# A change to a kernel

A Trainium2 kernel in raw Bass. Each change is traced through the code before it is run; then its result is given, and at the end why.

## The inputs

From the reference program:

~~~python
D_MODEL = 1024
BATCH = 1
SEQ = 1024
DEPTH = 1
DEC_BATCH = 1
DEC_SEQ = 256
PAST_LEN = 128
D_MIX = D_MODEL
D_CONV = D_MIX // 2
D_FOURIER = D_MIX - D_CONV
CONV_HEADS = 8
FOURIER_GROUPS = 8
FOURIER_GROUP_DIM = D_FOURIER // FOURIER_GROUPS
CONV_WIDTH = 3
CONV_PAD = (CONV_WIDTH - 1) // 2
D_IN = 3 * D_CONV + D_FOURIER
N_EXPERTS = 16
CAPACITY_FACTOR = 2
D_FF = 2816
EPS = 1e-6
kernel_name = "hybrid_conv_fourier_ec_encoder"
_drawn_inputs = setup_inputs
def setup_inputs(seed: int = 0) -> dict:
    key = jax.random.key(seed)
    ks = jax.random.split(key, 16)
    f32 = jnp.float32
    nrm = lambda k, shape, scale: jax.random.normal(k, shape, f32) * scale
    gain = lambda k, shape: 1.0 + 0.02 * jax.random.normal(k, shape, f32)
    return {
        "x_prompt": jax.random.normal(ks[0], (BATCH, SEQ, D_MODEL), f32),
        "x_sample": jax.random.normal(ks[1], (DEC_BATCH, DEC_SEQ, D_MODEL), f32),
        "norm_mix": gain(ks[2], (DEPTH, D_MODEL)),
        "w_in": nrm(ks[3], (DEPTH, D_MODEL, D_IN), D_MODEL ** -0.5),
        "conv_w": nrm(ks[4], (DEPTH, CONV_WIDTH, D_CONV), CONV_WIDTH ** -0.5),
        "g_conv": gain(ks[5], (DEPTH, D_CONV)),
        "g_fourier": gain(ks[6], (DEPTH, D_FOURIER)),
        "w_out": nrm(ks[7], (DEPTH, D_MIX, D_MODEL), D_MIX ** -0.5),
        "norm_ffn": gain(ks[8], (DEPTH, D_MODEL)),
        "w_router": nrm(ks[9], (DEPTH, D_MODEL, N_EXPERTS), D_MODEL ** -0.5),
        "w_gate": nrm(ks[10], (DEPTH, N_EXPERTS, D_MODEL, D_FF), D_MODEL ** -0.5),
        "w_up": nrm(ks[11], (DEPTH, N_EXPERTS, D_MODEL, D_FF), D_MODEL ** -0.5),
        "w_down": nrm(ks[12], (DEPTH, N_EXPERTS, D_FF, D_MODEL), D_FF ** -0.5),
        "norm_final": gain(ks[13], (D_MODEL,)),
    }
def setup_inputs(seed=0):
    import zlib
    import numpy as np
    out = dict(_drawn_inputs(seed))
    spreads = {}
    factors = {'g_conv': 4.461, 'g_fourier': 4.509, 'norm_ffn': 5.091, 'norm_final': 2.739}
    for name, (base, spread) in spreads.items():
        noise = np.random.default_rng([zlib.crc32(name.encode()), seed]).standard_normal(out[name].shape)
        drawn = base * np.exp(spread * noise) if base else spread * noise
        out[name] = __import__('jax').numpy.asarray(drawn.astype(out[name].dtype))
    for name, factor in factors.items():
        out[name] = (out[name] * factor).astype(out[name].dtype)
    return out
~~~

## The kernel

This version passes the check below. Parts that the changes do not touch are left out, as marked.

~~~python
from contextlib import ExitStack
import concourse.bass as bass
import numpy as np
from concourse import mybir
F32 = mybir.dt.float32
F32R = mybir.dt.float32r
U32 = mybir.dt.uint32
ALU = mybir.AluOpType
ACT = mybir.ActivationFunctionType
AX_X = mybir.AxisListType.X
P = 128
D = 1024
SEQ, DEC = 1024, 256
T = SEQ + DEC
# ... lines 15 to 19 left out
E = 16
F = 2816
FB = F // P
HID = 4 * P
NC = F // HID + 1
INS = 4 * NC - 2
CAP, CAPS = 2 * SEQ // E, 2 * DEC // E
C = CAP + CAPS
UNITS = INS + FB // 2
FW = 2 * P
KH = KD // 2
LASTS = [1 + 4 * c for c in range(NC)]
BATCH = ((0, 1), (2, 3), (4, 5))
NB = len(BATCH)
DOWNS = (INS + 6, UNITS - 1)
ENDS = [LASTS[b[-1]] for b in BATCH] + list(DOWNS)
LAST_ENDS = ENDS[:NB] + [INS + 4, UNITS - 1]
TURNS = [min(n for n in range(len(ENDS)) if ENDS[n] > LASTS[c]) for c in range(NC)]
SAMPLE = NC + len(DOWNS)
UNIT = 2 * D
QS = P // CAPS
DQ = D // QS
RAW = 11
SPL = 3
EPS = 1e-6
HE = SEQ // 4 + 2
HO = SEQ // 4
SE = DEC // 4 + 2
SO = DEC // 4
LARGE = 2 * HE + 2 * HO
SMALL = 2 * SE + 2 * SO
HB = SEQ // 4 // P
BIG = HB * LARGE + HE
FOLDS = 7
AB_T = T
HALF = SEQ // 2
FX = 7
ROWS_STOP = {1: (0, 1, 2)}
SQUARES = {8: 0, 10: 1, 12: 2}
ROWS_UNIT = {INS + 1: (3,), INS + 2: (4,), INS + 3: (5,), INS + 6: (6,), INS + 7: (7, 8), INS + 8: (9,)}
GROUPS = ((0, 4), (4, 8), (8, TILES))
HOME = (0, 1, 2, 0, 1, 2, 3, 4, 5, 6)
STORE = (0, 1, 2, 0, 1, 2, 0, 0, 3, 3)
EARLY = 3
IDLE = {7: 0, 8: 20, RAW + 1: 0}
PROJ = 4 * JH
PT = SEQ // P
SBLK = 3 * JH
RING = 3
ENDS0 = [RAW - 2] + ENDS[1:]
PIECE = (((0, 0, P), (1, 0, P), (2, 0, 2 * P)), ((3, P, P), (4, 0, P), (5, 0, P), (6, P, P)), ((7, P, P), (8, 0, 2 * P)), ((9, 0, 2 * P),))
PIECES = len(PIECE)
WIDE = [sum(w for _, _, w in p) for p in PIECE]
WAVE = (((0, P, 2 * P), (3 * P, 4 * P)), ((5 * P, 6 * P), (7 * P, 8 * P)))
WAVE_S = 9 * P
WAVES_AT = (0, 2, 3)
def slot_of(i):
    return (i + RAW - EARLY) % RAW
def build(nc, x, norm_mix, w_in, conv_w, g_conv, g_fourier, w_out, norm_ffn, w_router, w_gate, w_up, w_down,
          norm_final, dft_d, dft_s, out):
    acc = nc.dram_tensor("acc_dram", (T, D), F32).ap()
    xn_d = nc.dram_tensor("xn_dram", (T, D), F32).ap()
    x_t = x.rearrange("(t p) d -> t p d", p=P)
    acc_q = acc.rearrange("t (q d) -> (t q) d", q=QS)
    acc_t = acc.rearrange("(t p) d -> t p d", p=P)
    xn_t = xn_d.rearrange("(t p) d -> t p d", p=P)
    xn_q = xn_d.rearrange("t (q d) -> (t q) d", q=QS)
    out_t = out.rearrange("(t p) d -> t p d", p=P)
    out_q = out.rearrange("t (q d) -> (t q) d", q=QS)
    win_v = w_in[0].rearrange("(k p) e -> p k e", p=P)
    wout_v = w_out[0].rearrange("(k p) d -> k p d", p=P)
    gate_v = w_gate[0].rearrange("e (k p) f -> e p k f", p=P)
    up_v = w_up[0].rearrange("e (k p) f -> e p k f", p=P)
    down_v = w_down[0].rearrange("e (b p) d -> e p b d", p=P)
    with ExitStack() as ctx:
        base = 16512
        def at(name, offset, shape, dt=F32):
            return nc.alloc_sbuf_tensor_at(name, shape, dt, offset=base + offset)
        def sem(name):
            return ctx.enter_context(nc.semaphore(name))
        KB = 1024
# ... lines 101 to 121 left out
        hTs = [at(f"hTs{n}", o * KB + 256, [P, KH, DEC]) for n, o in enumerate((193, 202))]
        piece = [at(f"piece{n}", (181 + 4 * n) * KB, [P, KD, P]) for n in range(RING)]
        us = [at(f"us{n}", o * KB + 256, [P, DEC]) for n, o in enumerate((197, 198, 200))]
        tcs = at("tcs", 199 * KB + 256, [P, DEC])
        sqs = at("sqs", 201 * KB + 256, [P, DEC])
        vs = at("vs", 117 * KB, [P, DEC + 2])
        qcs = at("qcs", 118 * KB + 256, [P, DEC])
        sums = at("sums", 198 * KB + 256, [P, SEQ])
        fold = at("fold", 90 * KB, [P, T])
        tmp = at("tmp", 195 * KB + 512, [P, T // 2])
        tab_h = at("tab_h", 80 * KB, [P, BIG], F32R)
        tab_l = at("tab_l", 164 * KB, [P, BIG], F32R)
        tsm = at("tsm", 190 * KB + 512, [P, 2, SMALL], F32R)
        qcp = at("qcp", 192 * KB + 768, [P, HE + HO + SE + SO])
        qf = at("qf", 164 * KB, [P, T])
        sqf = at("sqf", 169 * KB, [P, T])
        woc_h = at("woc_h", 100 * KB, [P, JH, D], F32R)
        woc_l = [at(f"woc_l{k}", (164 + 4 * k) * KB, [P, D], F32R) for k in range(JH)]
        woc_raw = at("woc_raw", 164 * KB, [P, JH, D])
        wof_raw = [at(f"wof_raw{k}", o * KB, [P, D]) for k, o in enumerate((148, 156, 48, 36))]
        wof_h = at("wof_h", 0, [P, JH, D], F32R)
        wof_l = [at(f"wof_l{k}", o * KB, [P, D], F32R) for k, o in enumerate((40, 44, 48, 36))]
        ysh = [at(f"ysh{n}", o * KB, [P, KD, P], F32R) for n, o in enumerate((140, 20))]
        ysl = [at(f"ysl{n}", o * KB, [P, KD, P], F32R) for n, o in enumerate((144, 16))]
        xr = [at(f"xr{n}", o * KB, [P, D]) for n, o in enumerate((52, 64))]
        xn = at("xn", 56 * KB, [P, 2, D])
        xnT = [at(f"xnT{n}", o * KB, [P, KD, P]) for n, o in enumerate((24, 28, 32, 76, 91, 95))]
        gffn = at("gffn", 68 * KB, [P, D])
        x1t = at("x1t", 160 * KB, [P, D])
        lgT = [at(f"lgT{n}", o * KB, [P, P]) for n, o in enumerate((75, 104))]
        aff = at("aff", 72 * KB, [P, 3, TILES, E])
        A0 = at("A0", 149 * KB, [E, HALF])
        A1 = at("A1", 151 * KB, [E, HALF])
        v0 = at("v0", 153 * KB, [E, CAP])
        v1 = at("v1", 153 * KB + 512, [E, CAP])
        i0 = at("i0", 154 * KB, [E, CAP], U32)
        i1 = at("i1", 154 * KB + 512, [E, CAP], U32)
        i0f = at("i0f", 155 * KB, [E, CAP])
        i1f = at("i1f", 155 * KB + 512, [E, CAP])
        keep = at("keep", 156 * KB, [E, CAP])
# ... lines 162 to 175 stand in the diff
        g = at("g", 48 * KB, [P, FB * GB], F32R)
        gs = at("gs", 72 * KB, [P, FB, CAPS])
        xT = at("xT", 76 * KB, [P, 2, KD, P], F32R)
        xTs = at("xTs", 84 * KB, [P, KD, CAPS])
        xg = at("xg", 86 * KB, [P, D])
        xgs = at("xgs", 90 * KB, [P, DQ])
        yP = at("yP", 94 * KB, [P, D])
        yS = at("yS", 98 * KB, [P, DQ])
        pv = at("pv", 110 * KB, [P, 3, HID])
        sv = at("sv", 108 * KB, [P, HID])
        svs = at("svs", 205 * KB, [P, 2, P])
        pvs = at("pvs", 75 * KB, [P, 2, P])
        fx = [at(f"fx{n}", o * KB, [P, D]) for n, o in enumerate((86, 90, 94, 86, 90, 94, 181, 185, 189, 193))]
        gfinq = at("gfinq", 98 * KB, [P, DQ])
        accP = at("accP", 99 * KB, [P, D])
        accS = at("accS", 103 * KB, [P, DQ])
        fj = at("fj", 99 * KB, [P, D])
        gfin = at("gfin", 104 * KB, [P, D])
        same = at("same", 206 * KB, [P, P])
        M0 = 116 * KB + 256
        M1 = 206 * KB + 512
        ident = at("ident", M1, [P, P])
        gmix = at("gmix", M1 + 512, [P, KD])
        gm2 = at("gm2", M1 + 544, [P, KD])
        cw = at("cw", M1 + 576, [P, 3, JH])
        ones = at("ones", M1 + 640, [P, 2])
        eps = at("eps", M1 + 1312, [P, 1])
        rt2 = at("rt2", M1 + 1344, [P, 2])
        ss = at("ss", M1 + 672, [P, 4])
        rr = at("rr", M1 + 704, [P, 4])
        rn = at("rn", M1 + 736, [P, 2, TILES])
        rm = at("rm", M1 + 832, [P, 2, TILES])
        idxT = at("idxT", M1 + 928, [P, 48], U32)
        gateT = at("gateT", M1 + 1120, [P, 48])
        wr = at("wr", 74 * KB, [P, KD, CAPS])
        gidx = at("gidx", M0, [P, 2], U32)
        sidx = at("sidx", M0 + 32, [P, 2], U32)
# ... lines 213 to 220 left out
        qidxT = at("qidxT", M0 + 384, [P, E], U32)
        ps = ctx.enter_context(nc.psum_tensor("ps", [P, 8, 512], F32))
        psf = ps[:, :, :].rearrange("p b n -> p (b n)")
        def bank(b, n=1):
# ... lines 225 to 290 left out
        lg_ps = sem("lg_ps")
# ... lines 292 to 301 left out
        lists_ps = sem("lists_ps")
        listed = sem("listed")
# ... lines 304 to 307 left out
        raw_in = [sem(f"raw_in{s}") for s in range(RAW)]
        sh_ok = sem("sh_ok")
# ... lines 310 to 347 left out
        frt_ok = sem("frt_ok")
        fr_ok = sem("fr_ok")
        fo_ok = sem("fo_ok")
        def turned_home(t):
            return t % 4 if t < PT else t - PT + 4
        def sample_ops(j):
            return 2 + (5 + 6 * (j - 1) if j else 0)
        def first_block(c):
            return 4 * c - 2 if c else 0
        def blocks(c):
            return 4 if c else 2
        def first_unit(c):
            return LASTS[c - 1] + 1 if c else 0
        def chunk_of(i):
            return (i + 2) // 4
        def up_bank(c):
            if c == 0:
                return bank(3)[:, 0:FW]
            return bank((0, 4)[c % 2])
        def gate_bank(c):
            if c == 0:
                return bank(3)[:, FW:2 * FW]
            return bank((1, 5)[c % 2])
        def turned(c):
            return bank((3, 7)[c % 2])[:, 0:blocks(c) * P].rearrange("p (b n) -> p b n", b=blocks(c))
        def turned_s(b):
            return bank(3 if b == NB - 1 else 6)
        def batch_blocks(b):
            first = first_block(BATCH[b][0])
            return first, sum(blocks(c) for c in BATCH[b])
        def three(eng, o, a_h, a_l, b_h, b_l, first, last):
            eng.matmul(o, a_h, b_h, start=first, stop=False, skip_group_check=True)
# ... lines 380 to 386 stand in the diff
            def load_win(n):
                if n < JH:
                    col = 3 * DH + n * P
                else:
                    j, q = divmod(n - JH, 3)
                    col = (1, 2, 0)[q] * DH + j * P
                sp.dma_start(win_raw[:, n % 2, :, :], win_v[:, :, col:col + P]).then_inc(win_in[n % 2], 16)
            for t in range(2):
                sp.dma_start(xt[:, t, :], x_t[t]).then_inc(raw_in[t], 16)
            sp.dma_start(gmix[:, :], norm_mix[0].rearrange("(k p) -> p k", p=P), allow_slow_non_contiguous=True).then_inc(gmix_in, 16)
            load_win(0)
            for t in range(2, 5):
                sp.dma_start(xt[:, t, :], x_t[t]).then_inc(raw_in[t], 16)
            load_win(1)
            for t in range(5, TILES):
                sp.dma_start(xt[:, t, :], x_t[t]).then_inc(raw_in[t], 16)
            sp.dma_start(gm2[:, 0:JH], g_conv[0].rearrange("(k p) -> p k", p=P), allow_slow_non_contiguous=True).then_inc(const_in, 16)
            sp.dma_start(gm2[:, JH:KD], g_fourier[0].rearrange("(k p) -> p k", p=P), allow_slow_non_contiguous=True).then_inc(const_in, 16)
            for i in range(3):
                sp.dma_start(cw[:, i, :], conv_w[0, i].rearrange("(k p) -> p k", p=P), allow_slow_non_contiguous=True).then_inc(const_in, 16)
            for n in range(2, PROJ):
                sp.wait_ge(winl_ok, n - 1)
                load_win(n)
                if n == 12:
                    sp.wait_ge(nrm_ps, 1)
                    for k in range(JH):
                        sp.dma_start(woc_raw[:, k, :], wout_v[k]).then_inc(woc_in, 16)
            def load_piece(m):
                j, q = divmod(m, 3)
                col = (1, 2, 0)[q] * DH + j * P
                sp.dma_start(piece[m % RING][:, :, :], win_v[:, :, col:col + P]).then_inc(piece_in[m % RING], 16)
            sp.wait_ge(u_done, PROJ - 1)
# ... lines 419 to 426 left out
            def load_unit(e, i):
                if i < INS:
                    c = chunk_of(i)
                    w, kn = blocks(c) * P, KD // blocks(c)
                    fs = slice(first_block(c) * P, first_block(c) * P + w)
                    r = i - first_unit(c)
                    ks = slice(r * kn, (r + 1) * kn)
                    dst = unit_at(e, i).rearrange("p (k f) -> p k f", k=kn)
                    sp.dma_start(dst[:, :, 0:w], up_v[e, :, ks, fs]).then_inc(raw_in[slot_of(i)], 16)
                    sp.dma_start(dst[:, :, w:2 * w], gate_v[e, :, ks, fs]).then_inc(raw_in[slot_of(i)], 16)
                else:
                    j = i - INS
                    src = down_v[e, :, 2 * j:2 * j + 2, :]
                    dst = raw[:, slot_of(i), :].rearrange("p (b d) -> p b d", b=2)
                    sp.dma_start(dst, src).then_inc(raw_in[slot_of(i)], 16)
# ... lines 442 to 457 left out
            for m in range(RING, SBLK):
                sp.wait_ge(u_done, PROJ + 1 + m - RING + 1)
                load_piece(m)
            sp.wait_ge(u_done, PROJ + 1 + SBLK)
            load_unit(0, 0)
            load_unit(0, 1)
            sp.wait_ge(nrm_ps, 3)
            sp.wait_ge(ysl_ok, 2 * PT + 2)
            for i in range(2, 5):
                load_unit(0, i)
            sp.wait_ge(oc_done, PT + 1)
            load_unit(0, 5)
            load_unit(0, 6)
            sp.wait_ge(routed, 1)
            load_unit(0, 7)
            sp.wait_ge(x2_ok, PT + 2)
            sp.dma_start(acc_t[PT], xr[0][:, :]).then_inc(acc_out[0], 16)
            sp.wait_ge(x1_ok, TILES + 1)
            sp.wait_ge(oc_done, PT + 2)
            load_unit(0, 8)
            load_unit(0, 9)
            load_unit(0, 10)
            sp.wait_ge(xn_ok, PT + 3)
            sp.dma_start(xn_t[PT], xn[:, 0, :]).then_inc(xn_out[0], 16)
            sp.wait_ge(x2_ok, PT + 3)
            sp.dma_start(acc_t[PT + 1], xr[1][:, :]).then_inc(acc_out[1], 16)
            sp.wait_ge(xn_ok, PT + 4)
            sp.dma_start(xn_t[PT + 1], xn[:, 1, :]).then_inc(xn_out[1], 16)
            def released(i):
                if i < INS:
                    return chunk_of(i) + 1
# ... lines 489 to 495 stand in the diff
                for i in range(UNITS):
                    if i < RAW:
                        sp.wait_ge(pe_s, e * SAMPLE + (released(i - RAW + UNITS) - SAMPLE))
                    else:
                        sp.wait_ge(pe_s, e * SAMPLE + released(i - RAW))
                    load_unit(e, i)
            for s in range(4):
                sp.wait_ge(f_out[s], 16 * STORE.count(s))
            sp.wait_ge(z_out, 32)
        @block.gpsimd
        def _(pool):
            for s, n in ((of_done, 2), (x1_ok, 1), (x2_ok, 1), (xn_ok, 2), (nT_ps, 2),
                         (acc_out[0], 16), (acc_out[1], 16), (xn_out[0], 16), (xn_out[1], 16),
                         (yS_ok, 1)):
                pool.sem_inc(s, n)
            pool.memset(ident[:, :], 0.0).then_inc(ident_ok, 1)
            pool.memset(ones[:, :], 1.0).then_inc(ident_ok, 1)
            pool.memset(eps[:, :], EPS).then_inc(ident_ok, 1)
            pool.wait_ge(ident_ok, 3)
            pool.affine_select(out=ident[:, :], in_=ident[:, :], compare_op=ALU.not_equal, fill=1.0, base=0,
                               pattern=[[-1, P]], channel_multiplier=1).then_inc(ident_ok, 1)
            sv_ = dft_s.rearrange("h p n -> p h n")
            pool.wait_ge(xs_ok, 7)
            pool.dma_start(dd[:, :, :], dft_d.rearrange("p (h n) -> p h n", h=2)).then_inc(dd_in, 16)
            pool.dma_start(tab_h[:, :], sv_[:, 0, 0:BIG]).then_inc(tab_in, 16)
            pool.dma_start(tab_l[:, :], sv_[:, 1, 0:BIG]).then_inc(tab_in, 16)
            pool.dma_start(tsm[:, :, :], sv_[:, :, BIG:]).then_inc(tab_in, 16)
            def folds_of(j):
                H1, Q1 = SEQ // 2, SEQ // 4
                half_ = sums[:, :].rearrange("p (h s) -> p h s", h=2)
                quarter = fold[:, 0:SEQ].rearrange("p (q m) -> p q m", q=4)
# ... lines 527 to 571 left out
            pool.memset(wr[:, :, E:CAPS], 0.0).then_inc(wr_ok, 1)
# ... lines 573 to 579 left out
            pool.memset(vs[:, DEC + 1:DEC + 2], 0.0).then_inc(ps_ok, 1)
            for j in range(JH):
# ... lines 582 to 584 left out
                pool.tensor_tensor(vs[:, 1:DEC + 1], us[0][:, :], us[1][:, :], ALU.mult).then_inc(ps_ok, 1)
# ... lines 586 to 613 left out
                                        bass.IndirectOffsetOnAxis(gidx[:, 0:1], 0)).then_inc(xg_in[0], 16)
                pool.indirect_dma_start(xgs[:, :], None, xn_q,
                                        bass.IndirectOffsetOnAxis(gidx[:, 1:2], 0)).then_inc(xg_in[1], 16)
            def scatter(e, first=False):
                if not first:
                    pool.wait_ge(added[0], e * 16)
                    pool.wait_ge(added[1], e * 16)
                pool.tensor_copy(sidx[:, 0:1], idxT[:, bass.ds(e, 1)]).then_inc(cg_ok, 1)
                pool.tensor_copy(sidx[:, 1:2], qidxT[:, bass.ds(e, 1)]).then_inc(cg_ok, 1)
                pool.tensor_copy(cgate[:, 0:1], gateT[:, bass.ds(e, 1)]).then_inc(cg_ok, 1)
                pool.tensor_copy(cgate[:, 1:2], gateT[:, bass.ds(e + 32, 1)]).then_inc(cg_ok, 1)
                pool.wait_ge(cg_ok, e * 4 + 4)
                pool.wait_ge(yP_ok, e + 1)
                pool.sem_inc(lone, 1)
                pool.indirect_dma_start(acc, bass.IndirectOffsetOnAxis(sidx[:, 0:1], 0), yP[:, :], None,
                                        compute_op=ALU.add).then_inc(added[0], 16)
                pool.wait_ge(yS_ok, e + 2)
                pool.sem_inc(lone, 1)
                pool.indirect_dma_start(acc_q, bass.IndirectOffsetOnAxis(sidx[:, 1:2], 0), yS[:, :], None,
                                        compute_op=ALU.add).then_inc(added[1], 16)
            pool.wait_ge(listed, 1)
            for s in range(2):
                pool.wait_ge(xn_out[s], 16 * (PT // 2 + 1))
            pool.wait_ge(ysl_ok, 2 * PT + 4)
            pool.indirect_dma_start(xg[:, :], None, xn_d[0:SEQ, :],
                                    bass.IndirectOffsetOnAxis(idxT[:, 0:1], 0)).then_inc(xg_in[0], 16)
            pool.sem_inc(asked, 1)
            first_sum(PT + 1, 1)
            pool.wait_ge(listed, 2)
            for s in range(2):
                pool.wait_ge(xn_out[s], 16 * (TILES // 2 + 1))
                pool.wait_ge(acc_out[s], 16 * (TILES // 2 + 1))
# ... lines 646 to 652 stand in the diff
                gather(e + 1, e + 1)
                scatter(e)
            def load_rows(t):
                pool.dma_start(fx[t][:, :], acc_t[t]).then_inc(f_in[HOME[t]], 16)
            def store_rows(t):
                pool.wait_ge(fo_ok, t + 1)
                pool.dma_start(out_t[t], fx[t][:, :]).then_inc(f_out[STORE[t]], 16)
            pool.wait_ge(added[0], (E - 1) * 16)
            pool.wait_ge(added[1], (E - 1) * 16)
            pool.tensor_copy(sidx[:, 0:1], idxT[:, E - 1:E]).then_inc(cg_ok, 1)
            pool.tensor_copy(sidx[:, 1:2], qidxT[:, E - 1:E]).then_inc(cg_ok, 1)
            pool.tensor_copy(cgate[:, 0:1], gateT[:, E - 1:E]).then_inc(cg_ok, 1)
            pool.tensor_copy(cgate[:, 1:2], gateT[:, E + 31:E + 32]).then_inc(cg_ok, 1)
            pool.dma_start(gfin[:, :], norm_final.partition_broadcast(P)).then_inc(gfin_in, 16)
            for q in range(QS):
                pool.dma_start(gfinq[q * CAPS:(q + 1) * CAPS, :],
                               norm_final[q * DQ:(q + 1) * DQ].partition_broadcast(CAPS)).then_inc(gfin_in, 16)
            pool.wait_ge(xg_ps, E)
            pool.wait_ge(xgs_ps, E)
            for t in range(3):
                load_rows(t)
            pool.wait_ge(sh_ok, (E - 1) * UNITS + INS)
            for t in range(3):
                store_rows(t)
            pool.wait_ge(pe_unit, (E - 1) * UNITS + INS)
            for t in range(3, 6):
                pool.wait_ge(f_out[HOME[t]], 16)
                load_rows(t)
            pool.wait_ge(cg_ok, E * 4)
            pool.wait_ge(fs_ok, 3)
            pool.indirect_dma_start(accP[:, :], None, acc,
                                    bass.IndirectOffsetOnAxis(sidx[:, 0:1], 0)).then_inc(acc_in, 16)
# ... lines 685 to 699 left out
        def _(act):
# ... lines 701 to 734 left out
            def halves(j):
# ... lines 736 to 740 left out
                act.activation(tmp[:, SEQ // 2:T // 2], u[:, SEQ + DEC // 2:T], ACT.Copy).then_inc(tmp_ok, 1)
# ... lines 742 to 827 left out
            def turned_rows(t):
                act.wait_ge(nT_ps, t + 3)
                if 3 < t < PT:
                    act.wait_ge(lg_ps, t // 4)
                act.activation(xnT[turned_home(t)][:, :, :], bank(4 if t < PT else 6, 2).rearrange("p (k t) -> p k t", k=KD), ACT.Copy).then_inc(nT_ok, 1)
            def group_logits(n):
                act.wait_ge(lg_ps, n + 1)
# ... lines 835 to 839 left out
            def group_rows(n):
                act.wait_ge(aT_ps, n + 1)
                act.activation((A0, A1, A2)[n][:, :], bank(7)[0:E, 0:(HALF, HALF, DEC)[n]], ACT.Copy).then_inc(A_ok, 1)
# ... lines 843 to 879 left out
            def sample_copy(m):
# ... lines 881 to 884 left out
                act.activation(us[q][:, :], bank(m % 2)[:, 0:DEC], ACT.Copy).then_inc(uc_ok, 1)
            def sample_taps(j):
                act.wait_ge(ps_ok, sample_ops(j) + 1)
                for i, dst in enumerate((tcs, us[0], us[1])):
                    act.activation(dst[:, :], vs[:, i:i + DEC], ACT.Copy, scale=cw[:, i, j:j + 1]).then_inc(t_ok, 1)
# ... lines 890 to 920 left out
            def split_hi(e, i):
                act.wait_ge(raw_in[slot_of(i)], e * 80 + ((32, 64, 80)[i // RAW] + 16 * (slot_of(i) < TILES)))
                if isinstance(e, int) and e == 0 and i < SPL:
# ... lines 924 to 926 left out
                else:
                    act.wait_ge(pe_unit, e * UNITS + (i - SPL + 1))
                act.activation(spl_h[:, i % SPL, :], unit_at(e, i), ACT.Copy).then_inc(sh_ok, 1)
            def gathered_hi(n, first=0):
                act.wait_ge(xg_ps, n)
                act.activation(xT[:, 0, first:, :], bank(4, 2)[:, first * P:].rearrange("p (k c) -> p k c", k=KD - first),
                               ACT.Copy).then_inc(xTh_ok, 1)
            def gathered_quarters(n):
                act.wait_ge(xgs_ps, n)
                act.activation(xTs[:, :, :].rearrange("p (q h) c -> p h q c", q=QS),
                               bank(2)[:, 0:2 * P].rearrange("p (h q c) -> p h q c", h=2, q=QS), ACT.Copy).then_inc(xTs_ok, 1)
            def silu_p(e, c):
                act.wait_ge(pe_unit, e * UNITS + (LASTS[c] + 1))
# ... lines 940 to 954 left out
            def product_s(e, b):
                f, w = batch_blocks(b)
                act.wait_ge(sT_ok, e * NB + (b + 1))
                act.activation(gs[:, f:f + w, :], turned_s(b)[:, 0:w * CAPS].rearrange("p (b n) -> p b n", b=w),
# ... lines 959 to 971 left out
            def expert(e, last):
                first = isinstance(e, int) and e == 0
                ends = ENDS0 if first else LAST_ENDS if last else ENDS
                for i in range(UNITS):
                    if i in LASTS:
                        silu_p(e, LASTS.index(i))
                    if first and i == 1:
                        turned_rows(PT + 1)
                    if first and i == 3:
                        group_exp(2)
                    if first and i == 4:
                        group_rows(2)
                    if i == UNITS - 1 and not last:
                        act.wait_ge(pe_unit, e * UNITS + UNITS)
# ... lines 986 to 988 left out
                    if first and RAW + 1 <= n <= ends[0] + SPL:
                        pass
                    elif n < UNITS:
                        split_hi(e, n)
                    elif not last:
                        split_hi(e + 1, n - UNITS)
                    if last and i in SQUARES:
                        row_squares(SQUARES[i])
                    if first and i == 0:
                        turned_rows(PT)
                    if first and i == 2:
                        group_logits(2)
                    if first and i == ends[0]:
# ... lines 1002 to 1004 left out
                        gathered_quarters(1)
                    if i in ends:
# ... lines 1007 to 1015 left out
                        if first and b == 0:
                            split_hi(e, RAW + 1)
                        if b < NB:
                            silu_s(e, b)
                        if b == NB and not last:
                            gathered_hi(e + 2)
                            gathered_quarters(e + 2)
# ... lines 1023 to 1026 left out
                    if i == UNITS - 1 and not last:
# ... lines 1028 to 1050 left out
        def _(dve):
# ... lines 1052 to 1086 left out
            def sums_of(j):
# ... lines 1088 to 1092 left out
                H1, H2 = SEQ // 2, DEC // 2
# ... lines 1094 to 1115 left out
            def short_waves(j):
# ... lines 1117 to 1120 left out
                H = DEC // 4
                dve.tensor_tensor(ysm[:, 0:DEC // 2 + 1:2], b[:, 0:H + 1], qcp[:, o:o + H + 1], ALU.subtract).then_inc(yf_ok, 1)
                dve.tensor_tensor(ysm[:, DEC - 2:DEC // 2:-2], b[:, 1:H], qcp[:, o + 1:o + H], ALU.add).then_inc(yf_ok, 1)
                o, b = o + SE, b[:, 2 * SE:]
                dve.tensor_tensor(ysm[:, 1:DEC // 2:2], b[:, 0:H], qcp[:, o:o + H], ALU.subtract).then_inc(yf_ok, 1)
                dve.tensor_tensor(ysm[:, DEC - 1:DEC // 2:-2], b[:, 0:H], qcp[:, o:o + H], ALU.add).then_inc(yf_ok, 1)
# ... lines 1127 to 1209 left out
            def top(h, first, count):
                A, v, idx = ((A0, v0, i0), (A1, v1, i1), (A2, v2, i2))[h]
                dve.wait_ge(A_ok, h + 1)
                for r in range(first, first + count):
# ... lines 1214 to 1219 left out
                    if r < (CAP, CAP, CAPS)[h] // 8 - 1:
# ... lines 1221 to 1280 left out
            dve.wait_ge(top_ok[0], CAP // 8 * 3 - 1)
# ... lines 1282 to 1286 left out
            dve.wait_ge(top_ok[1], CAP // 8 * 3 - 1)
            back = slice(CAP - 1, None, -1)
# ... lines 1289 to 1304 left out
            def sample_lists():
                dve.wait_ge(top_ok[2], CAPS // 8 * 3 - 1)
                dve.tensor_scalar(i2f[:, :], i2[:, :], float(QS), None, ALU.mult).then_inc(cast_ok, 1)
                dve.tensor_copy(svals[:, :].rearrange("p (q c) -> p q c", q=QS),
                                v2[:, :].unsqueeze(1).broadcast_to([E, QS, CAPS])).then_inc(pick_ok, 1)
                dve.wait_ge(cast_ok, 3)
                for q in range(QS):
                    dve.tensor_scalar(qidxf[:, q * CAPS:(q + 1) * CAPS], i2f[:, :], float(QS * SEQ + q), None,
                                      ALU.add).then_inc(pick_ok, 1)
            def sample_turned():
                dve.wait_ge(lists_ps, 3)
                dve.tensor_copy(qidxT[:, :], bank(6)[:, 2 * E:3 * E]).then_inc(listed, 1)
                dve.tensor_copy(gateT[:, 32:32 + E], bank(6)[:, 3 * E:4 * E]).then_inc(routed, 1)
            def split_lo(e, i):
                dve.wait_ge(sh_ok, e * UNITS + (i + 1))
                dve.tensor_tensor(spl_l[:, (i + 2) % SPL, :], unit_at(e, i), spl_h[:, i % SPL, :].bitcast(F32),
                                  ALU.subtract).then_inc(sl_ok, 1)
            def gathered_lo(n, first=0):
                dve.wait_ge(xTh_ok, n)
                dve.tensor_tensor(xT[:, 1, first:, :], bank(4, 2)[:, first * P:].rearrange("p (k c) -> p k c", k=KD - first),
                                  xT[:, 0, first:, :].bitcast(F32), ALU.subtract).then_inc(xTl_ok, 1)
# ... lines 1326 to 1343 left out
                dve.tensor_tensor(gb[:, :, 0:P], turned(c), gb.bitcast(F32)[:, :, P:2 * P], ALU.subtract).then_inc(gl_ok, 1)
            def row_scale(t):
                if t == 0:
                    dve.wait_ge(gfin_in, 16 * (1 + QS))
                dve.wait_ge(frt_ok, t + 1)
                dve.reciprocal(frr[:, t:t + 1], fss[:, TILES + t:TILES + t + 1]).then_inc(fr_ok, 1)
                dve.wait_ge(fr_ok, t + 1)
                dve.scalar_tensor_tensor(out=fx[t][:, :], in0=fx[t][:, :], scalar=frr[:, t:t + 1], in1=gfin[:, :],
                                         op0=ALU.mult, op1=ALU.mult).then_inc(fo_ok, 1)
            def adder():
                dve.tensor_tensor(same[:, 0:CAPS], ident[:, 0:CAPS], ident[:, CAPS:2 * CAPS], ALU.add).then_inc(same_ok, 1)
                for q in range(2, QS):
                    dve.wait_ge(same_ok, q - 1)
                    dve.tensor_tensor(same[:, 0:CAPS], same[:, 0:CAPS], ident[:, q * CAPS:(q + 1) * CAPS], ALU.add).then_inc(same_ok, 1)
                dve.wait_ge(same_ok, QS - 1)
                for q in range(1, QS):
                    dve.tensor_copy(same[:, q * CAPS:(q + 1) * CAPS], same[:, 0:CAPS]).then_inc(same_ok, 1)
            def expert(e, last):
                first = isinstance(e, int) and e == 0
                ends = ENDS0 if first else LAST_ENDS if last else ENDS
                for i in range(UNITS):
                    if i in LASTS:
                        product(e, LASTS.index(i))
                    n = i + SPL
                    if first and i == 0:
                        normed(PT + 1, 1)
                    if first and i == 3:
                        group_logits(2)
                        group_shift(2)
                        group_share(2)
                    if first and i == 4:
                        top(2, 0, 2)
# ... lines 1376 to 1389 stand in the diff
                            if TURNS[c] == b:
                                product_lo(e, c)
                        if last:
                            for t in ROWS_STOP.get(b, ()):
                                row_scale(t)
                        if first and b == 0:
                            split_lo(e, RAW + 1)
                        if b < NB:
                            product_s(e, b)
                        if b == NB and not last:
                            gathered_lo(e + 2)
                    if last:
                        if i == 0:
                            adder()
                        for t in ROWS_UNIT.get(i, ()):
                            row_scale(t)
            dve.memset(pvs[:, 0, :], 0.0).then_inc(pS_ok, 1)
            dve.wait_ge(asked, 1)
            split_lo(0, 0)
            sample_sum(PT, 0)
            split_lo(0, 1)
            dve.wait_ge(xTh_half, 1)
            dve.tensor_tensor(xT[:, 1, 0:KH, :], bank(4).rearrange("p (k c) -> p k c", k=KH),
                              xT[:, 0, 0:KH, :].bitcast(F32), ALU.subtract).then_inc(xTl_half, 1)
            gathered_lo(1, KH)
            normed(PT, 0)
            sample_sum(PT + 1, 1)
            split_lo(0, 2)
            expert(0, False)
            with nc.Fori(1, E - 1, engines=(dve.engine,), hint_back_edge=True) as e:
                expert(e, False)
            expert(E - 1, True)
            for k, (ps_, rows_, gain) in enumerate(((bank(0, 2), accP, gfin), (bank(6)[:, 0:DQ], accS, gfinq))):
                if k == 0:
                    dve.wait_ge(pe_unit, E * UNITS)
# ... lines 1425 to 1436 left out
        def _(pe):
# ... lines 1438 to 1458 left out
            def project_ahead(n, t0, t1, tiles, turns):
                u = bank(3 * n, 3)
                pe.wait_ge(hTh_ok, tiles)
                for i, (w, h) in enumerate(((win_h, hT_h), (win_l, hT_h), (win_h, hT_l))):
# ... lines 1463 to 1468 left out
                    for k in range(KD):
                        last = pe.matmul(u[:, t0:t1], w[:, n, k, :], h[:, k, t0:t1], start=(k == 0 and i == 0),
                                         stop=(k == KD - 1 and i == 2), skip_group_check=True)
                        if (i, k) in turns:
                            if turns[i, k] == 2:
                                idle_turns(12, 2)
# ... lines 1475 to 1523 left out
            def idle_turns(count, at_bank=0):
                for _ in range(count):
                    pe.transpose(bank(at_bank)[:, 0:P], ident[:, :], ident[:, :])
            pe.wait_ge(ident_ok, 4)
            idle_turns(24)
            for t in range(2):
                turn_x(t)
            idle_turns(7)
# ... lines 1532 to 1534 left out
            idle_turns(12, 2)
# ... lines 1536 to 1578 left out
            def router(n):
# ... lines 1580 to 1584 left out
                for k in range(KD):
                    for t in range(a, b):
                        q = t - a
                        last = pe.matmul(bank((6, 6, 2)[n])[q * CAPS:(q + 1) * CAPS, 0:P], wr[:, k, :], xnT[turned_home(t)][:, k, :],
                                         start=k == 0, stop=k == KD - 1, skip_group_check=True)
                last.then_inc(lg_ps, 1)
# ... lines 1591 to 1617 left out
            def sample_block(m, after):
# ... lines 1619 to 1623 left out
                for k in range(KD):
                    last = pe.matmul(bank(m % 2)[:, 0:DEC], piece[m % RING][:, k, :], hTs[k // KH][:, k % KH, :],
# ... lines 1626 to 1658 left out
            def gathered(n):
                pe.wait_ge(xg_in[0], n * 16)
                for k in range(KD):
                    last = pe.transpose(bank(4, 2)[:, k * P:(k + 1) * P], xg[:, k * P:(k + 1) * P], ident[:, :])
                    if k == KH - 1 and isinstance(n, int) and n == 1:
                        last.then_inc(xg_half, 1)
                last.then_inc(xg_ps, 1)
            def gathered_quarters(n):
                pe.wait_ge(xg_in[1], n * 16)
                for h in range(2):
                    last = pe.transpose(bank(2)[:, h * P:(h + 1) * P], xgs[:, h * P:(h + 1) * P], ident[:, :])
                last.then_inc(xgs_ps, 1)
# ... lines 1671 to 1700 left out
            def sample_in(e, c, n):
                w, kn = blocks(c) * P, KD // blocks(c)
                for k in range(KD):
                    i = first_unit(c) + k // kn
                    u = unit_at(e, i)[:, (k % kn) * 2 * w:(k % kn + 1) * 2 * w]
                    for q in range(QS):
                        o = bank(2)[q * CAPS:(q + 1) * CAPS, n * FW:(n + 1) * FW]
                        if c == 0:
                            o, v_ = o[:, 0:P], u[:, q * P:(q + 1) * P]
                        else:
                            v_ = u.rearrange("p (m f) -> p m f", m=2)[:, :, q * P:(q + 1) * P]
                        last = pe.matmul(o, xTs[:, k, :], v_, start=k == 0, stop=k == KD - 1, skip_group_check=True)
                last.then_inc(pe_s, 1)
            def sample_down(e, first, end):
                for i in range(first, end + 1):
                    for b in range(2):
                        f = 2 * (i - INS) + b
                        for q in range(QS):
                            last = pe.matmul(bank(6)[q * CAPS:(q + 1) * CAPS, 0:DQ], gs[:, f, :],
                                             raw[:, slot_of(i), b * D + q * DQ:b * D + (q + 1) * DQ],
                                             start=f == 0, stop=f == FB - 1, skip_group_check=True)
                last.then_inc(pe_s, 1)
            def turn(e, c):
                pe.wait_ge(p_ok, e * NC + (c + 1))
                if c or not (isinstance(e, int) and e == 0):
                    pe.wait_ge(gl_ok, e * NC + max(c - 1, 0))
                for b in range(blocks(c)):
                    last = pe.transpose(turned(c)[:, b, :], pv[:, c % 3, b * P:(b + 1) * P], ident[:, :])
                last.then_inc(pT_ok, 1)
            def turn_s(e, b):
                pe.wait_ge(pS_ok, e * (NB + 1) + (b + 3))
                if b or not (isinstance(e, int) and e == 0):
                    pe.wait_ge(gs_ok, e * NB + b)
                o = 0
                for n, c in enumerate(BATCH[b]):
                    last = pe.transpose(turned_s(b)[:, o:o + P], pvs[:, n, :], ident[:, :])
                    o += blocks(c) * CAPS
                last.then_inc(sT_ok, 1)
            def expert(e, last_expert):
                later = not (isinstance(e, int) and e == 0)
                ends = LAST_ENDS if last_expert else ENDS if later else ENDS0
                for i in range(UNITS):
                    if not later and i in IDLE:
                        idle_turns(IDLE[i], 6 if i < RAW else 7)
                    pe.wait_ge(sl_ok, e * UNITS + (i + 1))
                    if i == 0 and not later:
                        pe.wait_ge(xTl_half, 1)
                    if i == 1 and not later:
                        pe.wait_ge(xTl_ok, 1)
                    if i == 0 and later:
                        pe.wait_ge(xTl_ok, e + 1)
                        if later:
                            pe.wait_ge(gs_ok, e * NB)
                    if i == first_unit(2) and later:
                        pe.wait_ge(yP_ok, e)
                    if i < INS:
                        prompt_in(e, i)
                    else:
                        f = 2 * (i - INS) + 1
                        pe.wait_ge(gl_ok, e * NC + (min(c for c in range(NC) if first_block(c) + blocks(c) > f) + 1))
                        prompt_down(e, i)
                    if not later:
                        if i < 2:
                            rows_turned(PT + i)
                        if i == 2:
                            router(2)
                        if i == 3:
# ... lines 1768 to 1779 stand in the diff
                    if b == 1 and later:
                        pe.wait_ge(yS_ok, e + 1)
                    if 0 < b <= NB:
                        turn_s(e, b - 1)
# ... lines 1784 to 1791 stand in the diff
                        for n, c in enumerate(BATCH[b]):
                            sample_in(e, c, n)
                    else:
                        first = INS if b == NB else ends[b - 1] + 1
                        f = 2 * (i - INS) + 1
                        pe.wait_ge(gs_ok, e * NB + (min(n for n in range(NB) if sum(batch_blocks(n)) > f) + 1))
                        sample_down(e, first, i)
            pe.wait_ge(ysl_ok, 2 * PT + 1)
            pe.wait_ge(x2_ok, PT + 1)
            half(0, 1, of_done, 2)
            pe.wait_ge(ps_ok, sample_ops(JH - 1) + 6)
            pe.wait_ge(A_ok, 2)
            norm_sums_sample()
            pe.wait_ge(ysl_ok, 2 * PT + 2)
            pe.wait_ge(nT_ok, PT)
            half(1, 1, of_done, 4)
            pe.wait_ge(oc_ok, PT + 1)
            pe.wait_ge(ysl_ok, 2 * PT + 3)
            half(0, 0, oc_done, 2, {1: lambda: list_turned(idxf, 4, 6, 0, True), 3: lambda: list_turned(vals, 5, 7, 1, True)})
            pe.wait_ge(ysl_ok, 2 * PT + 4)
            pe.wait_ge(uc_ok, JH + SBLK)
            half(1, 0, oc_done, 0, {3: turn_first})
            expert(0, False)
            with nc.Fori(1, E - 1, engines=(pe.engine,), hint_back_edge=True) as e:
                expert(e, False)
            expert(E - 1, True)
            pe.wait_ge(same_ok, 2 * QS - 2)
            pe.wait_ge(z_sq, 2)
            pe.matmul(bank(7)[:, 0:1], same[:, :], zss[:, 1:2], start=True, stop=True).then_inc(z_ps, 1)
def split12(a):
    a = a.astype(np.float32)
# ... lines 1823 to 1825 left out
def tables():
# ... lines 1827 to 1846 left out
    dft_s = np.stack(split12(np.concatenate([large, middle, along(DEC, DEC // 2)], axis=1)))
# ... lines 1848 to 1850 left out
def kernel(**inputs):
# ... lines 1852 to 1855 left out
    named = {"x": np.concatenate([np.asarray(inputs["x_prompt"]).reshape(SEQ, D), np.asarray(inputs["x_sample"]).reshape(DEC, D)])}
# ... lines 1857 to 1867 left out
    return y[0:SEQ].reshape(1, SEQ, D), y[SEQ:T].reshape(1, DEC, D)
~~~

## The check

Each version is built for the chip and then run in the instruction-level simulator with its race detector on. The run must end, and the outputs must be finite and agree with the reference within bounds. A version can fail by a data race, a semaphore race, a deadlock, NaN or inf, wrong values, a read of memory that it has not written, or a refusal by the build. The simulator fills memory that was never written with NaN and refuses most reads of bytes that still belong to an earlier tile.

## Change 1, to the kernel above

~~~diff
--- before.py
+++ after.py
@@ -162,14 +162,15 @@
         gap = at("gap", 156 * KB + 512, [E, CAP])
         vals = at("vals", 157 * KB, [E, CAP])
         idxf = at("idxf", 157 * KB + 512, [E, CAP])
-        A2 = at("A2", 100 * KB, [E, DEC])
-        v2 = at("v2", 101 * KB, [E, CAPS])
-        i2 = at("i2", 101 * KB + 128, [E, CAPS], U32)
-        i2f = at("i2f", 101 * KB + 256, [E, CAPS])
-        svals = at("svals", 102 * KB, [E, CAP])
-        qidxf = at("qidxf", 103 * KB, [E, CAP])
+        A2 = at("A2", 105 * KB, [E, DEC])
+        v2 = at("v2", 106 * KB, [E, CAPS])
+        i2 = at("i2", 106 * KB + 128, [E, CAPS], U32)
+        i2f = at("i2f", 106 * KB + 256, [E, CAPS])
+        svals = at("svals", 107 * KB, [E, CAP])
+        qidxf = at("qidxf", 107 * KB + 512, [E, CAP])
         raw = at("raw", 117 * KB, [P, RAW, UNIT])
         spare = at("spare", 64 * KB, [P, UNIT])
+        spare2 = at("spare2", 94 * KB, [P, UNIT])
         spl_h = at("spl_h", 0, [P, SPL, UNIT], F32R)
         spl_l = at("spl_l", 24 * KB, [P, SPL, UNIT], F32R)
         GB = 2 * P
@@ -380,7 +381,7 @@
             eng.matmul(o, a_h, b_l, start=False, stop=False, skip_group_check=True)
             return eng.matmul(o, a_l, b_h, start=False, stop=last, skip_group_check=True)
         def unit_at(e, i):
-            return spare[:, :] if isinstance(e, int) and e == 0 and i == RAW else raw[:, slot_of(i), :]
+            return (spare, spare2)[i - RAW][:, :] if isinstance(e, int) and e == 0 and RAW <= i < RAW + 2 else raw[:, slot_of(i), :]
         block = ctx.enter_context(nc.Block())
         @block.sync
         def _(sp):
@@ -489,7 +490,9 @@
                 return NC + min(n for n in range(len(DOWNS)) if DOWNS[n] >= i) + 1
             sp.wait_ge(acc_out[1], 16 * (TILES // 2 + 1))
             load_unit(0, RAW)
-            for i in range(RAW + 1, UNITS):
+            sp.wait_ge(lg_ps, 3)
+            load_unit(0, RAW + 1)
+            for i in range(RAW + 2, UNITS):
                 sp.wait_ge(pe_s, released(i - RAW))
                 load_unit(0, i)
             with nc.Fori(1, E, engines=(sp.engine,), hint_back_edge=True) as e:
@@ -646,7 +649,7 @@
             pool.indirect_dma_start(xgs[:, :], None, xn_q,
                                     bass.IndirectOffsetOnAxis(qidxT[:, 0:1], 0)).then_inc(xg_in[1], 16)
             pool.wait_ge(routed, 2)
-            pool.wait_ge(sh_ok, RAW + 2)
+            pool.wait_ge(sh_ok, RAW + 3)
             gather(1, 1)
             scatter(0, True)
             with nc.Fori(1, E - 1, engines=(pool.engine,), hint_back_edge=True) as e:
@@ -1376,14 +1379,14 @@
                     if first and i == 5:
                         top(2, 2, 2)
                         sample_lists()
+                    if first and i == 6:
+                        sample_turned()
                     if first and RAW + 1 <= n <= ends[0] + SPL:
                         pass
                     elif n < UNITS:
                         split_lo(e, n)
                     elif not last:
                         split_lo(e + 1, n - UNITS)
-                    if first and i == 7:
-                        sample_turned()
                     if i in ends:
                         b = ends.index(i)
                         for c in range(NC):
@@ -1768,12 +1771,14 @@
                             logits_turned(2)
                         if i == 4:
                             group_turned(2)
-                        if i == 8:
+                        if i == 7:
                             list_turned(qidxf, 10, 6, 2, False)
                             list_turned(svals, 10, 6, 3, True)
                     if i not in ends:
                         continue
                     b = ends.index(i)
+                    if b == 0 and not later:
+                        gathered_quarters(1)
                     for c in range(NC):
                         if TURNS[c] == b:
                             turn(e, c)
@@ -1784,8 +1789,6 @@
                     if b == NB and not last_expert:
                         gathered(e + 2)
                         gathered_quarters(e + 2)
-                    if b == 0 and not later:
-                        gathered_quarters(1)
                     if b == 0:
                         pe.wait_ge(xTs_ok, e + 1)
                     if b < NB:
~~~

### Trace

1. The diff, hunk by hunk.
 - Allocations: A2, v2, i2, i2f, svals and qidxf move from 100..103.5 KB to 105..108 KB; new `spare2` at 94 KB, 2048 fp32 = 8 KiB, so 94..102 KB.
 - `unit_at`: for e = 0, units 11 and 12 go to spare and spare2.
 - SP: load of unit 12 now waits `lg_ps` 3 instead of `pe_s` 1; the loop starts at 13.
 - Pool: the wait on `sh_ok` before `gather(1, 1)` goes from 13 to 14.
 - DVE: `sample_turned()` (reads bank 6, increments listed and routed) moves from i = 7 after the split to i = 6 before the split.
 - PE: the two `list_turned` calls (bank 6) move from i = 8 to i = 7; `gathered_quarters(1)` (bank 2) moves ahead of `turn` at the first end.

2. Constants. FB = 22, NC = 6, INS = 22, UNITS = 33, LASTS = 1, 5, 9, 13, 17, 21. ENDS0 = 9, 13, 21, 28, 32. SPL = 3, RAW = 11, slot_of(i) = (i + 8) % 11, E = 16, P = 128.

3. Does anything live in 94..102 KB when unit 12 lands? xnT[4] is 91..95 KB and xnT[5] is 95..99 KB; `turned_home` gives them to tiles 8 and 9. Their printed reader is `router(2)`, whose last matmul does `last.then_inc(lg_ps, 1)`, and SP waits `lg_ps` 3. woc_h covers 100..116 KB and belongs to the output projection halves, issued on PE before `expert(0, False)`. The Trainium skill's TensorE page states that matmuls complete in program order, so `lg_ps` 3 covers PE reads there too. yP (94..98 KB) and yS (98..99 KB) get their first results from the down units 22 and up, after unit 12 is read by the splits and by `sample_in` at i = 13. accP at 99 KB is used in the last expert. Closed as far as the names are printed.

4. Do the moved small tiles clash? A2 105..106, v2 and i2 and i2f in 106..106.4, svals 107..107.5, qidxf 107.5..108 KB. lgT[1] ends at 104.5 KB, sv begins at 108 KB, gfin (104..108 KB) is loaded after the loop of experts. All were inside woc_h before and still are, and A2 is written at ACT i = 4 after `aT_ps` 3 from PE i = 4. Closed.

5. Can `raw_in[9]` be met by the wrong load? Units 1 and 12 both use slot number 9: 1 waits 32 + 16 = 48 and 12 waits 64 + 16 = 80. Load 12 follows `lg_ps` 3, from PE i = 2, which waited `sl_ok` 3, which DVE reaches after `sh_ok` 3, so ACT has passed its unit 1 wait. Unit 23 is the next one on slot 9 and waits `released(12)` = 4 on `pe_s`, after unit 12 is consumed. Closed.

6. Can the new waits form a cycle? SP's unit 13 waits `pe_s` 2, given by `sample_in` for chunk 1 at PE i = 9. PE i = 9 needs `sl_ok` 10, met by units already loaded, and `gathered_quarters(1)` needs `xg_in[1]`, which Pool issues after `listed` 2, before its `sh_ok` 14 wait. Pool's wait for 14 needs split_hi(13) at ACT i = 10, on unit 13. The next printed consumer of Pool's following gather is PE i = 28. No cycle.

7. Does the earlier `sample_turned` block DVE? At i = 6 it waits `lists_ps` 3 with split_lo(0) to split_lo(8) done, so `sl_ok` is 9. PE i = 7 waits `sl_ok` 8 and then runs `prompt_in(e, 7)` and the list turns, whose inputs come from `sample_lists()` at DVE i = 5. split_hi(8) waits `pe_unit` 6, which is unit 5 done. DVE's i = 6 block is released. The internal waits of prompt_in and list_turned are left out, but nothing printed makes them need split_lo(9). No deadlock shown.

8. What else does PE do to bank 6 around i = 7 and i = 8? The loop head reads `if not later and i in IDLE: idle_turns(IDLE[i], 6 if i < RAW else 7)`, with `IDLE = {7: 0, 8: 20, RAW + 1: 0}`. At i = 8 it issues 20 transposes, each `pe.transpose(bank(at_bank)[:, 0:P], ident[:, :], ident[:, :])`, to bank 6, columns 0..127, all partitions.
 - Before the change: PE i = 8 ran idle turns first, then prompt_in, then `list_turned(qidxf, 10, 6, 2, False)` and `list_turned(svals, 10, 6, 3, True)`. The lists landed over the idle garbage and no idle turn followed in bank 6.
 - After the change: PE i = 7 writes the lists to blocks 2 and 3 of bank 6; DVE reads them at `bank(6)[:, 2 * E:3 * E]` and `[:, 3 * E:4 * E]`, columns 32..47 and 48..63. Then i = 8 overwrites columns 0..127.

9. Does a wait order the idle turns after the DVE copies? From the list turns at i = 7, PE does `if i not in ends: continue` (7 is not in 9, 13, ...). At i = 8 the idle turns precede `pe.wait_ge(sl_ok, e * UNITS + (i + 1))`. Even that wait, `sl_ok` 9, is met by split_lo(8) at DVE i = 5, before `sample_turned`. Nothing printed in PE's path waits on `listed` or `routed`. The DVE copies are ordered after the lists by `dve.wait_ge(lists_ps, 3)` only, which also starts them just as PE moves on to the idle turns. So PE writes and DVE reads the same columns of bank 6 with no order. The Trainium skill's PSUM page says TensorE writing and VectorE reading one bank and quadrant at once is a collision, and nothing arbitrates. The suspicion holds, on every schedule as an unordered pair; if the simulator went on, the indices and gates could be pieces of the identity.

10. Rest of the diff. `gathered_quarters(1)` writes bank 2, columns 0..255; the earlier router(2) result in bank 2 was consumed by `group_logits(2)` at ACT i = 2, long before, since `lists_ps` and `xg_in[1]` depend on that chain. `turn` for chunk 0 uses bank 3, untouched by the swap. These close.

11. Weighing. The storage, slot and deadlock questions closed. The fault is the unchanged idle turns at i = 8 now following the lists in bank 6 while DVE copies them out. It comes in expert 0, before any output, and the race detector is on, so the forecast is a data race rather than the wrong indices that would follow.

Verdict before the run: it fails with a data race (chance of passing: 4 in 100).

### Result

The version failed with a data race.

~~~text
PsumBankConflict: PSUM bank conflict (core 0): DVE READ(ps) and the earlier PE WRITE(ps) both use PSUM bank 6, partitions 0-31, and nothing orders them: the earlier instruction is PE instruction #2195 and engine DVE is only synchronized with PE instructions through #2176.
Prior Instruction I-5972 :  PE Matmult out=[dt.float32@ps_set+3072:[[4096, 128], [1, 128]]] in=[dt.float32@ident_176_set:[[128, 128], [1, 128]], dt.float32@ident_176_set:[[128, 128], [1, 128]]] start_tensor_calc=True stop_tensor_calc=True is_transpose=True tile_size=(128, 128) tile_position=(0, 0) 
Current Instruction I-3102 : DVE TensorCopy wait:S[lists_ps]>=3 out=[dt.uint32@qidxT_200_set:[[16, 128], [1, 16]]] in=[dt.float32@ps_set+3104:[[4096, 128], [1, 16]]]  update:S[listed]++1
~~~

## Trying a fix

Steps 8 and 9 found it: PE #2195 is an idle transpose of unit 8, ps_set+3072 being bank 6 column 0; the DVE copy into qidxT reads from +3104, column 32, having waited only for lists_ps 3. The 20 transposes must again precede the lists in bank 6.

~~~diff
--- before.py
+++ after.py
@@ -62,5 +62,5 @@
 STORE = (0, 1, 2, 0, 1, 2, 0, 0, 3, 3)
 EARLY = 3
-IDLE = {7: 0, 8: 20, RAW + 1: 0}
+IDLE = {7: 20, 8: 0, RAW + 1: 0}
 PROJ = 4 * JH
 PT = SEQ // P
~~~

The idle turns now precede the lists of unit 7. They start after sl_ok 7, so DVE and ACT have passed their group work of i = 3, and the lists overwrite the transposes as before. The next printed write to bank 6 is turn_s at unit 13, after sl_ok 10 has put PE behind sample_turned. The risk is a left-out bank 6 reader, or a second fault around spare2 or the earlier quarter transposes. Chance of passing: 84 in 100.

The patched version passed the check.

The run confirms that the patched version passes the check; it was not run on a chip. The patch cures the fault by PE order, adds no wait, and keeps the moved list turns; it gives up only the idle turns' place at unit 8. The cause's "must again precede the lists in bank 6" is too strict: a PE wait on `routed` 2 before the turns of unit 8, or a bank that is free at that point, would also do. The count is 2 because `routed` 1 is already reached before unit 7 is loaded, and `sample_turned` gives the second increment. The pass proves no hunk alone.

## Why change 1 failed

The PSUM page of the Trainium skill gives the deciding rule: accesses by two engines to one bank and quadrant need an order, since the chip neither arbitrates nor stalls. Before the change PE issued the idle turns of i = 8 first and the lists after them, so in-order matmuls protected the lists. By that page a chip can be harmed too: collisions return wrong data, and late reads could take identity values as indices.

The trace in hindsight. Steps 8 and 9 decided it, with the right instructions, columns and missing wait; both hold. Step 3 is incomplete: its list for 94 to 102 KB omits `fold`, at 90 KB with 1280 fp32 per partition, 5 KiB, so 90 to 95 KB. It also omits `fx[2]` and `fx[5]` at 94 KB, `gfinq` at 98 KB and `fj` at 99 KB; the printed loads of the first three come only in the last expert, and the lines that use `fj` are left out. Steps 3, 7 and 10 rest partly on left-out lines: the users of `yP`, the inside of `prompt_in` and `list_turned`, and the readers of bank 2. The patched version keeps `spare2`, the new waits and the moved `gathered_quarters(1)`, so the simulator has no objection to them together; that settles nothing about a chip. Step 9's further harm, identity values used as indices, was not run, since the check stopped at the conflict.

To carry over. When a PSUM write is moved to an earlier loop iteration, list every write to that bank and quadrant between its new place and the reader's release, filler transposes included. Each one by another engine than the reader's needs an order that puts it after the read or, if it spares the moved write's bytes and does not start inside an accumulation group still open in that bank and quadrant, before the increment that the reader waits for; otherwise move it ahead of the moved write, if nothing there still reads or needs that bank and quadrant, or to another bank or quadrant that is free at that point.
